# A change to a kernel

A Trainium2 kernel in raw Bass. Each change is traced through the code before it is run; then its result is given, and at the end why.

## The inputs

From the reference program:

~~~python
D_MODEL = 1024
BATCH = 1
SEQ = 512
DEPTH = 2
GRID_W = 64
CTX_LEN = 256
MIX_WIDTH = D_MODEL
F_GROUPS = 4
F_CH = MIX_WIDTH // 2 // F_GROUPS
F_WIDTH = F_GROUPS * F_CH
H_DIFF = 4
DH = MIX_WIDTH // 2 // H_DIFF // 2
DV = 2 * DH
QK_WIDTH = H_DIFF * 2 * DH
ATT_WIDTH = H_DIFF * DV
F0 = 0
Q0 = F0 + F_WIDTH
K0 = Q0 + QK_WIDTH
V0 = K0 + QK_WIDTH
G0 = V0 + ATT_WIDTH
EVEN_IN = G0 + MIX_WIDTH
CONV_WIDTH = MIX_WIDTH
CONV_K = 3
ODD_IN = 4 * CONV_WIDTH
N_EVEN = (DEPTH + 1) // 2
N_ODD = DEPTH // 2
ROPE_BASE = 10000.0
Q_BLOCK = 128
EPS = 1e-6
ATTN_SCALE = DH ** -0.5
HEAD_DIM = 64
A_HEADS = 8
A_KV = 2
B_HEADS = 8
B_KV = 2
C_HEADS = 16
D_FF = 2816
WINDOW = 128
NA_KH = 8
NA_KW = 16
ROPE_THETA = 10000.0
EVEN_IN_2 = (A_HEADS + 2 * A_KV + B_HEADS + 2 * B_KV) * HEAD_DIM
EVEN_OUT = (A_HEADS + B_HEADS) * HEAD_DIM
ODD_IN_2 = 3 * C_HEADS * HEAD_DIM
ODD_OUT = C_HEADS * HEAD_DIM
NEG_INF = -1e30
_drawn_inputs = setup_inputs
def setup_inputs(seed=0):
    out = dict(first_inputs(seed))
    for name, value in second_inputs(seed + 1).items():
        if name != "x":
            out[name + "_2"] = value
    return out
def setup_inputs(seed=0):
    import zlib
    import numpy as np
    out = dict(_drawn_inputs(seed))
    spreads = {}
    factors = {'even_q_norm': 8.0,
     'even_k_norm': 8.0,
     'even_lambda_q1': 8.0,
     'even_subln': 6.927,
     'mix_norm_2': 2.692,
     'a_q_norm_2': 8.0,
     'a_k_norm_2': 8.0,
     'b_sink_2': 64.0,
     'c_rel_bias_2': 7.107}
    for name, (base, spread) in spreads.items():
        noise = np.random.default_rng([zlib.crc32(name.encode()), seed]).standard_normal(out[name].shape)
        drawn = base * np.exp(spread * noise) if base else spread * noise
        out[name] = __import__('jax').numpy.asarray(drawn.astype(out[name].dtype))
    for name, factor in factors.items():
        out[name] = (out[name] * factor).astype(out[name].dtype)
    return out
~~~

## The kernel

This version passes the check below. Parts that the changes do not touch are left out, as marked.

~~~python
import math
from contextlib import ExitStack
import concourse.bass as bass
from concourse import mybir
import numpy as np
P = 128
F32 = mybir.dt.float32
F32R = mybir.dt.float32r
ALU = mybir.AluOpType
ACT = mybir.ActivationFunctionType
AX = mybir.AxisListType
D = 1024
TOK = 512
# ... lines 14 to 24 left out
RAW = 4
# ... lines 26 to 34 left out
RAW0, SPL0 = {}, {}
# ... lines 36 to 49 left out
NVEC = _c
# ... lines 51 to 64 left out
def calls_before(c, what):
    return sum(1 for x in CALLS[:c] if (x[2] is not None if what == "norm" else x[4]))
# ... lines 67 to 74 stand in the diff
def inner(ap):
    return ap[:, 0:3 * P].rearrange("p (c r) -> p c r", r=ROWS)
# ... lines 77 to 82 left out
def in_two(ap):
    return ap.rearrange("p (a b) -> p a b", b=P)
def build(nc, wstream, vecs, lams, xt, ctxt, cmat, rope, dft, wmask, nmask, nbias, out):
    with ExitStack() as ctx:
        def sb(name, shape, dt=F32):
            return ctx.enter_context(nc.sbuf_tensor(name, shape, dt))
        def sem(name):
            return ctx.enter_context(nc.semaphore(name))
# ... lines 91 to 95 left out
        vec = sb("vec", [P, NVEC])
        mat = sb("mat", [P, 5, P])
        rt = sb("rt", [P, 4, TOK])
        tb = sb("tb", [P, 8, TOK])
        nb = sb("nb", [P, 5, TOK])
        par = sb("par", [P, 120])
# ... lines 102 to 105 left out
        pb = ctx.enter_context(nc.psum_tensor("pb", [P, 8, 512], F32))
# ... lines 107 to 118 left out
        FAB = [[area(22528 + 2048 * b + 1024 * s, 4, 256) for s in range(2)] for b in range(2)]
# ... lines 120 to 124 left out
        PTA = [[area(3072 * b + 1536 * s, 6, 2 * P) for s in range(2)] for b in range(2)]
        YA = [area(6144 + 4096 * s, KT, TOK) for s in range(2)]
        H = [area(4096 * s, KT, TOK) for s in range(2)]
# ... lines 128 to 133 left out
        E_PT = [[area(4096 * b + 2048 * s, 4, TOK) for s in range(2)] for b in range(2)]
        Y2 = [area(22528 + 4096 * s, KT, TOK) for s in range(2)]
        O_V = ar[:, 8192:17408].rearrange("p (z k q c) -> p z k q c", z=18, k=4, q=2)
        O_Y = [[ar[:, 8192 + 1024 * hp + TOK * s:8192 + 1024 * hp + TOK * (s + 1)] for hp in range(KT)] for s in range(2)]
        O_QK = [[[area(2048 * b + 1024 * w + 512 * s, 1, TOK)[:, 0, :] for s in range(2)]
                 for w in range(2)] for b in range(2)]
        O_PT = [[area((4096, 25600)[side] + 2048 * s, 4, TOK) for s in range(2)] for side in range(2)]
        O_H = [area(17408 + 4096 * s, KT, TOK) for s in range(2)]
        O_P = [tb[:, :, :].rearrange("p a b -> p (a b)")[:, 3 * P * i:3 * P * (i + 1)] for i in range(10)]
        def bias_buffer(hp):
            if hp % 2:
                return nb[:, 0:2, :].rearrange("p a b -> p (a b)")[:, 0:6 * P]
            return rt[:, 2:4, :].rearrange("p a b -> p (a b)")[:, 2 * P:8 * P]
# ... lines 147 to 153 stand in the diff
            return tiny[:, 32 + u:33 + u]
        C_WIN = tb[:, 3, 0:KT * 38].rearrange("p (k c) -> p k c", k=KT)
        S_BANKS = ((0, 1), (4, 5))
        T_BANKS = (3, 6, 7)
        def turned(n):
            w, side = divmod(n, 2)
# ... lines 160 to 169 left out
        def turn_place_b(n, width):
            bank, first, _ = turned(n)
# ... lines 172 to 175 left out
        VALUE_BANKS = (7, 6)
# ... lines 177 to 190 left out
        def weights(part, n, t=0):
# ... lines 192 to 200 left out
        VA_BANKS = (0, 1, 2, 4, 5, 3)
# ... lines 202 to 209 left out
        RING0 = COUNT["ada0"] // RAW
        GATE2 = 26
# ... lines 212 to 220 stand in the diff
        s_raw = [sem(f"raw_loaded{i}") for i in range(RAW)]
        s_apart = sem("first_output_group_loaded")
# ... lines 223 to 230 left out
        s_ada = sem("ada_groups_multiplied")
        s_ev = sem("banks_evacuated")
        s_ld = {n: sem("loaded_" + n) for n in ("vec", "mat", "x", "ctx", "rope", "rope2", "dft", "dftc", "x2", "wmask", "lams",
# ... lines 234 to 237 left out
        s_par = sem("params_ready")
# ... lines 239 to 263 left out
        bt = {n: sem("attn2_" + n) for n in ("s", "mx", "e", "sink", "r", "p", "t", "hi", "lo", "o", "yhi", "ylo")}
        ct = {n: sem("attn3_" + n) for n in ("s", "mx", "e", "p", "t", "hi", "lo", "o", "yhi", "y0", "ylo", "qk_hi", "bm", "r")}
        ht = {n: sem("conv_" + n) for n in ("s", "yhi", "ylo")}
# ... lines 267 to 271 left out
        TILE0, tiles = {}, 0
# ... lines 273 to 310 left out
        def _(sp):
            def free(seg, back, t=0):
                if seg == "ada1":
                    sp.wait_ge(s_ada, t * RAW + (COUNT["ada0"] + back + 1))
                else:
                    sp.wait_ge(s_split, t * RAW + (SPL0[seg] + back + 1))
            def load(g, j):
# ... lines 318 to 329 stand in the diff
                if seg == "ada0":
                    continue
# ... lines 332 to 334 left out
                for j in range(RAW):
                    if n == 1:
# ... lines 337 to 343 stand in the diff
                            many = GATE2 - GATE2 % RAW + (RAW if j < GATE2 % RAW else 0)
                        free(before, many - RAW + j)
# ... lines 346 to 348 left out
                if seg == "ada1":
                    sp.wait_ge(s_qm, 12)
                    sp.dma_start(APART, wstream[RAW0["even_out"]]).then_inc(s_apart, 16)
# ... lines 352 to 355 left out
                elif groups > RAW:
                    with sp.Fori(1, groups // RAW) as t:
# ... lines 358 to 363 left out
                        load(RAW0[seg] + groups + j, j)
                if seg == "even_out":
# ... lines 366 to 371 stand in the diff
                                     wstream[g:g + 2].rearrange("g p c -> p g c")).then_inc(s_gate2[p], 16)
        @block.gpsimd
        def _(pool):
            pool.memset(still[:, :], 0.0).then_inc(s_still, 1)
            pool.wait_ge(s_still, 1)
            def split(g, n, t=0, guard=True, pairs=False, after=None):
# ... lines 378 to 388 left out
                pool.tensor_tensor(lo, src, hi.bitcast(F32), ALU.subtract).then_inc(s_split, 1)
            masks = rt[:, 0:3, :].rearrange("p a b -> p (a b)")
            def split_half(g, n, half, nth):
                j, cols = n % RAW, slice(half * TOK, (half + 1) * TOK)
# ... lines 393 to 407 left out
                ins = pool.tensor_tensor(lo, raw[:, j, cols], hi.bitcast(F32), ALU.subtract)
                ins.then_inc(s_split if half == 1 else s_first, 1)
            def split_apart(half):
                cols = slice(half * TOK, (half + 1) * TOK)
# ... lines 412 to 422 left out
                ins = pool.tensor_tensor(w_lo[:, 0, cols], APART[:, cols], w_hi[:, 0, cols].bitcast(F32), ALU.subtract)
# ... lines 424 to 434 left out
            def bias_mask(w):
                hp, j = divmod(w, 4)
# ... lines 437 to 446 left out
            for seg, groups in SEGMENTS:
# ... lines 448 to 499 left out
                if seg == "odd2_qk":
                    pool.wait_ge(s_ld["nmask"], 16)
# ... lines 502 to 530 left out
        def _(pe):
            def arrived(n, t=0):
                pe.wait_ge(s_split, t + (n + 1))
            def bank_free(tile_no, t=0):
                if not (isinstance(t, int) and tile_no + t < 4):
                    pe.wait_ge(s_ev, t + (tile_no - 3))
            def group(bank, n, rhs, ready=None, t=0, kn=KT, k0=0, first=True, last=True,
                      middle=None):
                arrived(n, t)
                for k in range(kn):
# ... lines 541 to 544 left out
                    for i, (a, b) in enumerate(PASSES):
                        mm = pe.matmul(pb[:, bank, :], weights(a, n, t)[:, k * P:(k + 1) * P], rhs(b, k0 + k),
# ... lines 547 to 560 stand in the diff
                            bank_free(tile_no + i)
                            if halves:
                                pe.wait_ge(s_first, i + 1)
                            else:
                                arrived(n + i)
                        step(i, k, 0)
                        step(i, k, 1)
                    h_ready(norm)(k)
                    for i in range(many):
                        step(i, k, 2)
                for i in range(many):
                    if halves:
                        arrived(n + i)
                    for k in range(KT // 2, KT):
                        h_ready(norm)(k)
                        for q in range(3):
                            mm = step(i, k, q)
                    mm.then_inc(s_group, 1)
            def sum_squares_late(norm, bank=7, between=None):
# ... lines 580 to 584 left out
                pe.matmul(pb[:, bank, :], ones, sq[(KT - 1) % 2], start=False, stop=True).then_inc(ns["ss"], 1)
            def sum_squares_twice(norm, bank=7):
                pe.wait_ge(ns["ah"], norm0(norm, "ah") + 1)
                pe.wait_ge(s_ones, 1)
                pe.matmul(pb[:, bank, :], ones_r[:, :], acc_parts[0], start=True, stop=False)
                pe.wait_ge(ns["al"], norm0(norm, "al") + 1)
                pe.matmul(pb[:, bank, :], ones_r[:, :], acc_parts[1], start=False, stop=True).then_inc(ns["ss"], 1)
            def sum_squares(norm, bank=7, n=TOK):
                pe.wait_ge(ns["acc"], norm0(norm, "acc") + KT)
                pe.matmul(pb[:, bank, 0:n], ones, acc[:, 0:n], start=True, stop=True).then_inc(ns["ss"], 1)
            def h_ready(norm, part="lo"):
                return lambda k: pe.wait_ge(ns[part], norm0(norm, part) + k + 1)
# ... lines 597 to 620 stand in the diff
                    g = RAW0["ada1"] + i
                    pe.wait_ge(s_raw[g % RAW], ring_count(g))
# ... lines 623 to 628 left out
                    mm.then_inc(s_ada, 1)
            def second_gate(p):
                pe.wait_ge(s_gate2[p], 16)
                for i in (GATE2 + 2 * p, GATE2 + 2 * p + 1):
# ... lines 633 to 636 left out
                    mm.then_inc(s_ada, 1)
            def fold_rows(src, bank, first=0):
                for q in range(4):
                    mm = pe.matmul(pb[:, bank, first + 8 * q:first + 8 * q + 8], src[:, q * P:(q + 1) * P], fold, start=True, stop=True)
                mm.then_inc(s_turned, 1)
# ... lines 642 to 648 stand in the diff
                return pe.matmul(pb[:, i, :], weights(a, i)[:, k * P:(k + 1) * P], HA[b][:, k, 0:TOK],
                                 start=(k == 0 and q == 0), stop=(k == KT - 1 and q == 2))
            def gate_column(k, between_parts=None):
                h_ready("n0", "hi")(k)
                for i in range(EARLY):
                    if k == 0:
                        pe.wait_ge(s_first, i + 1)
                    if k == KT // 2:
                        arrived(i)
                    gate_step(i, k, 0)
                    gate_step(i, k, 1)
                if between_parts:
                    between_parts()
                h_ready("n0")(k)
                for i in range(EARLY):
                    gate_step(i, k, 2)
            def fold_second_half():
                pe.wait_ge(s_row, 2)
                pe.wait_ge(s_par, 1)
# ... lines 668 to 679 stand in the diff
                for k in range(6, KT):
                    h_ready("n0")(k)
# ... lines 682 to 684 left out
            for m in range(EARLY, 8):
                bank_free(TILE0["gate_in"] + m)
                group(m % 4, SPL0["gate_in"] + m, lambda b, k: HA[b][:, k, 0:TOK],
                      middle=(lambda: sum_squares("n0c", 6, CTX)) if m == 3 else None)
# ... lines 689 to 795 left out
            def scores_a(u):
# ... lines 797 to 800 left out
                for i, (a, b) in enumerate(PASSES):
                    for n0, n1, bank in ((0, TOK, 4), (TOK, KEYS, 5)):
                        for m in range(2):
                            rows = slice(64 * m, 64 * m + 64)
# ... lines 805 to 900 left out
            sum_squares_late("n1", 2, between=lambda: second_gate(0))
            for p in range(1, 3):
                second_gate(p)
# ... lines 904 to 910 stand in the diff
                for j in range(4):
                    bank_free(TILE0["odd_in"] + j, t * 4)
                    group(j, SPL0["odd_in"] + j, lambda b, k: H[b][:, k, :], None, t * 4)
            for m in range(8):
                bank_free(TILE0["odd_out"] + m)
                group(m % 4, SPL0["odd_out"] + m, lambda b, k: YO[b][:, k, :],
                      (lambda k: pe.wait_ge(ht["ylo"], k + 1)) if m == 0 else None)
            def ffn(name):
                n0, t0, norm, i = SPL0[name], TILE0[name], FFN_X[name], FFN_NUM[name]
                for j in range(4):
                    bank_free(t0 + j)
                    group(j, n0 + j, lambda b, k: H[b][:, k, :], h_ready(norm) if j == 0 else None,
# ... lines 923 to 957 left out
            def scores_b(w):
# ... lines 959 to 964 left out
                for q, (a, b) in enumerate(PASSES):
                    for side in range(2):
                        rows = slice(64 * side, 64 * side + 64)
# ... lines 968 to 1070 left out
            def scores_c(w):
                hp, j = divmod(w, 4)
                if w >= 1:
                    pe.wait_ge(ct["mx"], 2 * w)
                pe.wait_ge(s_ev, TILE0["odd2_qk"] + 2 * hp + 2)
                first, step = NEAR[j]
                qq, kk = O_QK[hp % 2]
                for i, (a, b) in enumerate(PASSES):
                    for side in range(2):
                        rows = slice(64 * side, 64 * side + 64)
                        mm = pe.matmul(in_two(pb[:, C_BANKS[side], 0:2 * P]), qq[a][rows, j * P:(j + 1) * P],
                                       blocks(kk[b][rows, :], first, step), start=(i == 0), stop=(i == 2))
                        if i == 2:
                            mm.then_inc(ct["s"], 1)
            def turn_c(w):
                for side in range(2):
                    n = 2 * w + side
                    pe.wait_ge(ct["p"], n + 1)
# ... lines 1089 to 1111 stand in the diff
                    pe.wait_ge(s_ev, TILE0["odd2_qk"] + (m - 1 if m > 1 else -4))
                    arrived(SPL0["odd2_qk"] + m)
                    if m == 0:
                        pe.wait_ge(ns["lo"], norm0("n6", "lo") + KT)
                for k in (2 * piece, 2 * piece + 1):
                    for i, (a, b) in enumerate(PASSES):
# ... lines 1118 to 1121 left out
            def out_c(m, k):
                n = SPL0["odd2_out"] + m
                if k == 0:
                    if m < 2:
                        pe.wait_ge(s_ev, TILE0["odd2_qk"] + 15 + m)
# ... lines 1127 to 1133 stand in the diff
                if k == KT - 1:
                    mm.then_inc(s_group, 1)
# ... lines 1136 to 1161 left out
        def _(act):
            act.dma_start(vec[:, :], vecs).then_inc(s_ld["vec"], 16)
            act.dma_start(x[:, :, :], xt).then_inc(s_ld["x"], 16)
            act.dma_start(mat[:, :, :], cmat).then_inc(s_ld["mat"], 16)
# ... lines 1166 to 1169 left out
            def norm_rstd(norm, bank=7, n=TOK, dst=rstd):
# ... lines 1171 to 1176 left out
                act.activation(dst[:, 0:n], sd[:, 0:n], ACT.Exp, scale=-0.5).then_inc(ns["rs"], 1)
            def norm_hi(norm, k, dst, t_in, shift=None):
                act.wait_ge(ns["t"], norm0(norm, "t") + k + 1)
                if shift is None:
                    act.activation(dst, t_in, ACT.Copy).then_inc(ns["hi"], 1)
                else:
                    act.activation(dst, t_in, ACT.Identity, bias=shift).then_inc(ns["hi"], 1)
# ... lines 1184 to 1187 left out
            act.wait_ge(s_ld["vec"], 16)
            act.wait_ge(s_czero, 2)
            act.activation(c_win[:, :, 7:8],
                           vec[:, VEC["cv"]:VEC["cv"] + 16].rearrange("p (k c) -> p k c", c=2)[:, :, 0:1],
                           ACT.Silu).then_inc(s_cwin, 1)
            act.activation(C_WIN[:, :, 6:8], vec[:, VEC["cv"]:VEC["cv"] + 16].rearrange("p (k c) -> p k c", c=2),
                           ACT.Silu).then_inc(s_csil, 1)
            act.preload_act_table_set(LN_EXP)
            act.wait_ge(s_ld["x"], 16)
            for k in range(KT):
                norm_square("n0", k, x[:, k, :])
# ... lines 1199 to 1205 stand in the diff
                if half:
                    act.dma_start(tb[:, 4:8, :].rearrange("p a b -> p (a b)"), ctxt).then_inc(s_ld["ctx"], 16)
                act.wait_ge(s_xr, 4 + 4 * half)
                act.wait_ge(s_par, half + 1)
                for k in range(4 * half, 4 * half + 4):
                    scale, shift = par[:, 16 + k:17 + k], par[:, 32 + k:33 + k]
# ... lines 1212 to 1217 left out
            act.wait_ge(s_ld["ctx"], 16)
# ... lines 1219 to 1227 left out
            act.dma_start(rt[:, :, :], rope).then_inc(s_ld["rope"], 16)
            act.wait_ge(ns["lo"], norm0("n0c", "lo") + 8)
            act.dma_start(nb[:, 0, 0:256], dft[:, 2048:2304]).then_inc(s_ld["dftc"], 16)
            act.dma_start(tb[:, 0:4, :].rearrange("p a b -> p (a b)"), dft[:, 0:2048]).then_inc(s_ld["dft"], 16)
            for m in range(3, 8):
                gate_silu(m)
                if m == 3:
                    act.wait_ge(s_ld["dftc"], 16)
                    act.activation(DFTC[0], nb[:, 0, 0:256], ACT.Copy).then_inc(s_dft_hi, 1)
                if m in (4, 5):
                    act.wait_ge(s_ld["dft"], 16)
# ... lines 1239 to 1241 left out
            for m in range(6):
                if m < 4:
# ... lines 1244 to 1246 left out
                    act.activation(FU[m % 2][0], pb[:, m % 4, :], ACT.Copy).then_inc(s_fu_hi, 1)
                if 1 <= m < 5:
                    g = m - 1
                    for half in range(2):
# ... lines 1251 to 1253 left out
                        act.activation(FAB[g % 2][0][:, 2 * half:2 * half + 2, :].rearrange("p a b -> p (a b)"),
                                       pb[:, 4 + half, :], ACT.Copy).then_inc(s_fab_hi, 1)
# ... lines 1256 to 1258 left out
            def qk_rotate(c, bank):
                out = rotated(c)
                for i in range(4):
                    to, of = 32 * i, 32 * (i ^ 1)
# ... lines 1263 to 1380 left out
            def hi_tiles(norm, shift=None, permute=False):
                for k in range(KT):
# ... lines 1383 to 1386 left out
                    dst, src = H[0][:, k, :], pb[:, 5 + k % 2, :] if norm == "n1" else tb[:, k % 2, :]
                    if permute:
                        dst, src = col_order(O_H[0][:, k, :]), by_column(src)
# ... lines 1390 to 1397 left out
            hi_tiles("n1", 56)
# ... lines 1399 to 1403 left out
                act.activation(tile(YO[0], t), tb[:, 6, :], ACT.Copy).then_inc(ht["yhi"], 1)
# ... lines 1405 to 1439 left out
            def v_hi(i):
                act.wait_ge(s_vt, i + 1)
                act.wait_ge(s_zero, 2 * (i + 1))
                for side in range(2):
                    cols = slice(64 * side, 64 * side + 64)
# ... lines 1445 to 1483 left out
            act.dma_start(rt[:, 0:3, :].rearrange("p a b -> p (a b)")[:, 0:8 * P], nmask)\
                .then_inc(s_ld["nmask"], 16)
# ... lines 1486 to 1500 left out
            def load_bias(hp):
                act.dma_start(bias_buffer(hp).rearrange("p (h c) -> p h c", h=2),
                              nbias[2 * hp:2 * hp + 2].rearrange("h p c -> p h c")).then_inc(s_nb[hp % 2], 16)
            def qk_hi(m):
                i, w = divmod(m, 2)
                if i >= 2:
                    act.wait_ge(ct["s"], 8 * (i - 1))
                act.wait_ge(s_group, SPL0["odd2_qk"] + m + 1)
                act.activation(O_QK[i % 2][w][0], pb[:, m % 2, :], ACT.Copy, scale=-SCALE if w == 0 else 1.0)\
                    .then_inc(ct["qk_hi"], 1)
# ... lines 1511 to 1513 left out
            qk_hi(1)
# ... lines 1515 to 1528 stand in the diff
                    for side in range(2):
                        p, col = O_P[2 * (v % 5) + side][:, 0:2 * P], 40 + 2 * (v % 4) + side
                        act.activation(p, p, ACT.Copy, scale=tiny[:, col:col + 1]).then_inc(ct["p"], 1)
# ... lines 1532 to 1542 stand in the diff
                    hp, j = divmod(w, 4)
                    for side in range(2):
                        act.wait_ge(ct["mx"], 2 * w + side + 1)
                        p, col = O_P[2 * (w % 5) + side][:, 0:2 * P], 2 * (w % 4) + side
                        act.activation(p, p, ACT.Exp, scale=-1.0, bias=tiny[:, 8 + col:9 + col],
                                       accum_out=tiny[:, 16 + col:17 + col]).then_inc(ct["e"], 1)
                    if j == 3 and hp + 2 < 8:
                        load_bias(hp + 2)
# ... lines 1551 to 1557 left out
        def _(dve):
            chain = [0]
            def link(ins):
                chain[0] += 1
                ins.then_inc(s_dve, 1)
                dve.wait_ge(s_dve, chain[0])
# ... lines 1564 to 1574 left out
            dve.wait_ge(s_ld["vec"], 16)
            dve.tensor_scalar(tiny[:, 48:56], vec[:, VEC["sink"]:VEC["sink"] + 8], -1.0, None, ALU.mult).then_inc(s_sinks, 1)
            dve.wait_ge(s_sinks, 1)
            dve.wait_ge(s_ld["x"], 16)
            for k in range(KT):
                norm_add("n0", k)
            dve.wait_ge(s_ld["mat"], 16)
            dve.tensor_copy(ones_r[:, :], ones).then_inc(s_ones, 1)
            dve.tensor_reduce(fold, ident.rearrange("p (c q) -> p q c", c=4)[:, 0:8, :], AX.X, ALU.add)\
                .then_inc(s_fold, 1)
            def by_chunk(ap):
                return ap.rearrange("p (c q) -> p c q", q=4)
# ... lines 1587 to 1599 stand in the diff
                    dve.wait_ge(ns["lo"], norm0(norm, "lo") + k - 1)
                dve.scalar_tensor_tensor(t_buf, src, scale, rs, ALU.mult, ALU.mult).then_inc(ns["t"], 1)
            def norm_lo(norm, k, dst_lo, dst_hi, t_buf, shift=None):
                dve.wait_ge(ns["hi"], norm0(norm, "hi") + k + 1)
                if shift is None:
                    dve.wait_ge(ns["t"], norm0(norm, "t") + k + 1)
                    dve.tensor_tensor(dst_lo, t_buf, dst_hi, ALU.subtract).then_inc(ns["lo"], 1)
                else:
                    dve.wait_ge(ns["t"], norm0(norm, "t") + k + 1)
                    dve.scalar_tensor_tensor(dst_lo, t_buf, shift, dst_hi, ALU.add, ALU.subtract)\
                        .then_inc(ns["lo"], 1)
            def n0_even(k):
                if k >= 2:
                    dve.wait_ge(ns["lo"], k - 1)
                dve.tensor_scalar(pb[:, 6, :], x[:, k, :], par[:, 16 + k:17 + k], par[:, 32 + k:33 + k],
                                  ALU.mult, ALU.add).then_inc(s_even, 1)
            def n0_lo(k):
                dve.wait_ge(s_odd if k % 2 else s_even, k // 2 + 1)
                dve.wait_ge(ns["hi"], k + 1)
                dve.tensor_tensor(HA[1][:, k, 0:TOK], pb[:, 6 + k % 2, :], HA[0][:, k, 0:TOK].bitcast(F32),
# ... lines 1620 to 1626 stand in the diff
                dve.wait_ge(s_xr, 4 + 4 * half)
# ... lines 1628 to 1651 left out
            dve.tensor_tensor(DFTC[1], nb[:, 0, 0:256], DFTC[0].bitcast(F32), ALU.subtract).then_inc(s_dft_lo, 1)
# ... lines 1653 to 1657 left out
            for m in range(6):
# ... lines 1659 to 1664 left out
                if 1 <= m < 5:
                    g = m - 1
                    for half in range(2):
                        dve.wait_ge(s_fab_hi, 2 * g + half + 1)
                        dst = [FAB[g % 2][s][:, 2 * half:2 * half + 2, :].rearrange("p a b -> p (a b)")
# ... lines 1670 to 1746 left out
            def v_part_lo(n):
                t = V_ORDER[n]
                bank = VA_BANKS[t]
# ... lines 1750 to 1762 left out
            def turned_lo(v, half):
                cols = slice((v % 2) * P, (v % 2) * P + P)
                dst = [PTA[v // 2 % 2][part][:, 3 * half:3 * half + 3, cols] for part in range(2)]
# ... lines 1766 to 1837 left out
            def tail(norm, seg, groups_per_tile, group0, tile0, scale, permute=False, bank0=0, banks=None):
# ... lines 1839 to 1843 left out
                for m in range(8):
# ... lines 1845 to 1848 left out
                    if norm == "n6":
# ... lines 1850 to 1854 left out
                        for side in range(2):
                            ins = dve.scalar_tensor_tensor(edges(H[1][:, m, :])[:, side], edge_columns(x[:, m, :])[:, side],
# ... lines 1857 to 1894 left out
            norm_tiles("n1", lambda k: par[:, 64 + k:65 + k], lambda k: par[:, 56 + k:57 + k])
# ... lines 1896 to 1973 left out
            def v_lo(i):
                dve.wait_ge(s_vhi, 6 + 2 * i + 2)
                for side in range(2):
                    cols = slice(64 * side, 64 * side + 64)
# ... lines 1978 to 1986 left out
            for w in range(32 + 6):
# ... lines 1988 to 2018 left out
                for s in half_side(w - 1):
                    if s % 4 == 3:
                        head = s // 4
                        dve.wait_ge(bt["yhi"], head + 1)
                        dve.tensor_tensor(Y2[1][:, head, :], pb[:, 2, :], Y2[0][:, head, :].bitcast(F32),
                                          ALU.subtract).then_inc(bt["ylo"], 1)
                for v in pair_late(w):
                    j = v % 4
                    c0, cs = (0, 4) if v < 16 else (chunks_of(j)[0], len(chunks_of(j)))
                    for side in range(2):
                        n = 2 * v + side
                        dst = [E_PT[side][part][:, c0:c0 + cs, j * P:(j + 1) * P] for part in range(2)]
                        dve.wait_ge(bt["hi"], 2 * v + 2 if v >= 16 and j in (0, 3) else n + 1)
                        dve.tensor_tensor(dst[1], turn_place_b(n, cs * P).rearrange("p (a b) -> p a b", a=cs),
                                          dst[0].bitcast(F32), ALU.subtract).then_inc(bt["lo"], 1)
# ... lines 2034 to 2036 left out
            def v_rows_lo(half):
                for t in range(4):
                    dve.wait_ge(s_vhi, 10 + 4 * half + t + 1)
                    dst = [O_V[:, 8 * half + 2:8 * half + 10, t, s, :] for s in range(2)]
                    dve.scalar_tensor_tensor(dst[1], pb[:, 4 * half + t, :].rearrange("p (z c) -> p z c", z=8),
                                             rcol[:, t:t + 1], dst[0].bitcast(F32), ALU.mult, ALU.subtract)\
# ... lines 2043 to 2045 left out
            def qk_lo(m):
                i, w = divmod(m, 2)
                dve.wait_ge(ct["qk_hi"], m + 1)
                dve.scalar_tensor_tensor(O_QK[i % 2][w][1], pb[:, m % 2, :], -SCALE if w == 0 else 1.0,
                                         O_QK[i % 2][w][0].bitcast(F32), ALU.mult, ALU.subtract)\
                    .then_inc(s_ev, 1)
            qk_lo(0)
            qk_lo(1)
# ... lines 2054 to 2073 stand in the diff
                    dve.wait_ge(ct["s"], 2 * w + 2)
                    dve.wait_ge(ct["bm"], 2 * w + 2)
                    for side in range(2):
                        p = O_P[2 * (w % 5) + side][:, 0:n]
                        dve.tensor_tensor_reduce(p, pb[:, C_BANKS[side], 0:n], p, 1.0, 3.0e38, ALU.add, ALU.min,
                                                 tiny[:, 8 + c + side:9 + c + side]).then_inc(ct["mx"], 1)
                if 2 <= w < 34:
# ... lines 2081 to 2087 stand in the diff
                if w < 32:
                    c = 2 * (w % 4)
                    dve.wait_ge(ct["e"], 2 * w + 2)
                    dve.reciprocal(tiny[:, 40 + c:42 + c], tiny[:, 16 + c:18 + c]).then_inc(ct["r"], 1)
# ... lines 2092 to 2110 left out
    half = DH // 2
# ... lines 2112 to 2120 left out
    norm = 1.0 / math.sqrt(TOK * P)
# ... lines 2122 to 2137 left out
def kernel(**inputs):
# ... lines 2139 to 2180 left out
    def cols(v):
# ... lines 2182 to 2184 left out
    def rows(v):
# ... lines 2186 to 2215 left out
~~~

## The check

Each version is built for the chip and then run in the instruction-level simulator with its race detector on. The run must end, and the outputs must be finite and agree with the reference within bounds. A version can fail by a data race, a semaphore race, a deadlock, NaN or inf, wrong values, a read of memory that it has not written, or a refusal by the build. The simulator fills memory that was never written with NaN and refuses most reads of bytes that still belong to an earlier tile.

## Change 1, to the kernel above

~~~diff
--- before.py
+++ after.py
@@ -67,8 +67,9 @@
 def chunks_of(j):
     return [k for k in (j - 1, j, j + 1) if 0 <= k < 4]
 NEAR = ((0, DH), (DH, P), (3 * DH, P), (5 * DH, DH))
-NEAR_CHUNKS = (slice(0, 4, 3), slice(0, 2), slice(1, 3), slice(2, 4))
-NEAR_VALUES = [[(0, 0, 2), (3, 0, 1), (1, 1, 2)], [(2, 2, 4), (1, 2, 3), (3, 3, 4)]]
+NEAR_CHUNKS = ((slice(0, 4, 3), slice(0, 2), slice(1, 3), slice(2, 4)),
+               (slice(1, 3), slice(2, 4), slice(0, 4, 3), slice(0, 2)))
+NEAR_VALUES = [[(0, slice(0, 2))], [(2, slice(2, 4)), (1, slice(1, 3)), (3, slice(0, 4, 3))]]
 def blocks(ap, first, step):
     block = ap[:, first:first + P]
     return bass.AP(block.tensor, block.offset, [block.ap[0], [step, 2], [1, P]])
@@ -147,7 +148,7 @@
         def pbuf(u):
             return tb[:, 3 * (u % 2):3 * (u % 2) + 3, :].rearrange("p a b -> p (a b)")
         fold = tiny[:, 56:64]
-        ADA_PAIRS = (0, 0, 0, 1, 1, 1, 1, 1, 1, 1, 1, 1, 1, 1, 1, 1)
+        ADA_PAIRS = (0, 0, 2, 1, 1, 1, 1, 1, 1, 1, 1, 1, 1, 1)
         V_ORDER = (3, 4, 2, 5, 0, 1)
         SUMS_AT = (9, 13, 17, 20)
         def sum0(u):
@@ -212,9 +213,10 @@
         GATE2_HOME = [flat(b) for b in (rt[:, :, :], tb[:, 0:4, :], tb[:, 4:8, :])]
         s_gate2 = [sem(f"second_gate_loaded{p}") for p in range(3)]
         ADA0 = [b.rearrange("p a b -> p (a b)") for b in (raw[:, 0:2, :], raw[:, 2:4, :], tb[:, 4:8, :], rt[:, :, :])]
-        ADA0_ORDER = (0, 1, 4, 5, 2, 3, 6, 7)
-        ADA0_PLACE = (0, 1, 2, 3, 2, 3, 2, 3)
+        ADA0_ORDER = (0, 1, 4, 5, 6, 7, 2, 3)
+        ADA0_PLACE = (2, 3, 0, 1, 2, 3, 2, 3)
         ADA0_USE = (1, 1, 1, 1, 2, 2, 3, 3)
+        FIRST_PART = 6
         EARLY = 3
         s_early = [sem(f"gate_first_half_loaded{j}") for j in range(EARLY)]
         s_ada0 = [sem(f"ada0_loaded{p}") for p in range(4)]
@@ -318,12 +320,12 @@
                 src = wstream[g] if isinstance(g, int) else wstream[bass.ds(g, 1)].rearrange("o p c -> p (o c)")
                 sp.dma_start(raw[:, j, :], src).then_inc(s_raw[j], 16)
             for i, p in enumerate(ADA0_ORDER):
-                if i == 4:
+                if i == FIRST_PART:
                     for j in range(EARLY):
-                        sp.wait_ge(s_ada, 2 * (j // 2) + 2)
+                        sp.wait_ge(s_ada, 2 * (j // 2) + 6)
                         sp.dma_start(raw[:, j, 0:TOK], wstream[RAW0["gate_in"] + j][:, 0:TOK]).then_inc(s_early[j], 16)
                 if i >= 4:
-                    sp.wait_ge(s_ada, 2 * (i - 2) + 2)
+                    sp.wait_ge(s_ada, 2 * (i - (4 if i < FIRST_PART else 2)) + 2)
                 sp.dma_start(ADA0[ADA0_PLACE[i]].rearrange("p (g c) -> p g c", g=2),
                              wstream[2 * p:2 * p + 2].rearrange("g p c -> p g c")).then_inc(s_ada0[ADA0_PLACE[i]], 16)
             for n, (seg, groups) in enumerate(SEGMENTS):
@@ -337,7 +339,7 @@
                         if j < EARLY:
                             sp.dma_start(raw[:, j, TOK:GW], wstream[RAW0[seg] + j][:, TOK:GW]).then_inc(s_raw[j], 16)
                             continue
-                        sp.wait_ge(s_ada, 4)
+                        sp.wait_ge(s_ada, 8)
                     else:
                         before, many = SEGMENTS[n - 1]
                         if before == "ada1":
@@ -366,6 +368,7 @@
                     sp.wait_ge(at["o"], 8)
                     sp.wait_ge(at["oad"], 4)
                     sp.wait_ge(s_split, SPL0["even_out"] + 1)
+                    sp.wait_ge(s_ld["x2"], 16)
                     for p in range(3):
                         g = RAW0["ada1"] + GATE2 + 2 * p
                         sp.dma_start(GATE2_HOME[p].rearrange("p (g c) -> p g c", g=2),
@@ -547,14 +550,12 @@
                                        start=(first and k == 0 and i == 0),
                                        stop=(last and k == kn - 1 and i == 2))
                 mm.then_inc(s_group, 1)
-            def side_by_side(many, tile_no, n, rhs, norm, halves=False, extra=None):
+            def side_by_side(many, tile_no, n, rhs, norm, halves=False):
                 def step(i, k, q):
                     a, b = HI_FIRST[q]
                     return pe.matmul(pb[:, i, :], weights(a, n + i)[:, k * P:(k + 1) * P], rhs(b, k),
                                      start=(k == 0 and q == 0), stop=(k == KT - 1 and q == 2))
                 for k in range(KT // 2):
-                    if extra and k == 2:
-                        extra()
                     h_ready(norm, "hi")(k)
                     for i in range(many):
                         if k == 0:
@@ -597,24 +598,27 @@
             def between(n):
                 pe.matmul(pb[:, 2, 0:n], ones, flat(mat[:, 0:4, :])[:, 0:n], start=True, stop=True)
             def ada0_pair(i):
-                p, bank = ADA0_ORDER[i], 0 if i < 4 else 3
+                p, bank = ADA0_ORDER[i], 0 if i < FIRST_PART else 3
                 place = ADA0_PLACE[i]
                 pe.wait_ge(s_ada0[place], 16 * ADA0_USE[i])
                 for c in range(4):
                     g, kk = 2 * p + c // 2, c % 2
                     k, q = 2 * (g % 4) + kk, g // 4
                     mm = pe.matmul(pb[32 * c:32 * c + 32, bank, :], C_WIN[:, k, 6 - 2 * q:38 - 2 * q],
-                                   ADA0[place][:, c * TOK:(c + 1) * TOK], start=(i % 4 == 0), stop=(i % 4 == 3))
+                                   ADA0[place][:, c * TOK:(c + 1) * TOK], start=(i in (0, FIRST_PART)), stop=(i in (FIRST_PART - 1, 7)))
                     if kk == 1:
                         mm.then_inc(s_ada, 1)
             pe.wait_ge(s_csil, 1)
-            for i in range(4):
+            for i in range(3):
                 ada0_pair(i)
+            sum_squares("n0")
+            ada0_pair(3)
+            ada0_pair(4)
             gains = vec[:, VEC["q_g"]:VEC["q_g"] + 4]
             pe.wait_ge(s_ld["mat"], 16)
             pe.matmul(pb[:, 5, 0:4], by_pairs, gains, start=True, stop=True)
             pe.matmul(pb[:, 5, 4:8], by_partners, gains, start=True, stop=True).then_inc(s_gains, 1)
-            sum_squares("n0")
+            ada0_pair(5)
             between(TOK)
             def ada_pair(u):
                 for i in (2 * u, 2 * u + 1):
@@ -642,7 +646,6 @@
             pe.wait_ge(s_row, 1)
             pe.wait_ge(s_fold, 1)
             fold_rows(tb[:, 2, :], 4)
-            ada0_pair(4)
             between(TOK)
             def gate_step(i, k, q):
                 a, b = HI_FIRST[q]
@@ -668,12 +671,11 @@
                 fold_rows(tb[:, 2, :], 4, 32)
             assert SPL0["gate_in"] == 0
             gate_column(0)
-            ada0_pair(5)
+            ada0_pair(6)
             gate_column(1)
-            ada0_pair(6)
             ada0_pair(7)
-            gate_column(2, fold_second_half)
-            gate_column(3)
+            gate_column(2)
+            gate_column(3, fold_second_half)
             gate_column(4)
             gate_column(5)
             for i in range(EARLY):
@@ -904,7 +906,8 @@
             def turn_second_gate():
                 pe.wait_ge(s_row, 4)
                 fold_rows(tb[:, 7, :], 7)
-            side_by_side(3, TILE0["odd_in"], SPL0["odd_in"], lambda b, k: H[b][:, k, :], "n1", extra=turn_second_gate)
+            side_by_side(3, TILE0["odd_in"], SPL0["odd_in"], lambda b, k: H[b][:, k, :], "n1")
+            turn_second_gate()
             bank_free(TILE0["odd_in"] + 3)
             group(3, SPL0["odd_in"] + 3, lambda b, k: H[b][:, k, :])
             with pe.Fori(1, 8) as t:
@@ -1089,23 +1092,23 @@
                     if side == 0 and w >= 2:
                         pe.wait_ge(ct["lo"], 2 * (w - 2) + 2)
                     for c in range(2):
-                        to = 1 - c if w % 4 == 0 else c
+                        to = 1 - c if w % 8 in (0, 6) else c
                         mm = pe.transpose(turn_place(w, side)[:, to * P:(to + 1) * P],
                                           O_P[2 * (w % 5) + side][:, c * P:(c + 1) * P], ident)
                     mm.then_inc(ct["t"], 1)
             def values_c(half, side):
                 hp, which = divmod(half, 2)
                 pe.wait_ge(ct["lo"], 4 * half + 2 + side + 1)
-                if side == 0 and half >= 2:
-                    pe.wait_ge(ct["ylo"], 2 * (half - 1))
-                for c, (k, q0, q1) in enumerate(NEAR_VALUES[which]):
-                    o0 = 2 * P * side + (q0 - 2 * which) * P
+                if which == 0 and hp >= 1:
+                    pe.wait_ge(ct["ylo"], 2 * (hp - 1) + side + 1)
+                for k, qs in NEAR_VALUES[which]:
                     for b in range(2):
-                        mm = pe.matmul(pb[:, VALUE_BANKS[half % 2], o0:o0 + (q1 - q0) * P],
+                        mm = pe.matmul(in_two(pb[:, VALUE_BANKS[side], :])[:, qs, :],
                                        O_V[:, 2 * hp + 2 + side, k, :, :].rearrange("p q c -> p (q c)"),
-                                       O_PT[side][b][:, k, q0 * P:q1 * P], start=(c == 0 and b == 0),
-                                       stop=(c == 2 and b == 1))
-                mm.then_inc(ct["o"], 1)
+                                       in_two(O_PT[side][b][:, (k + 2 * (hp % 2)) % 4, :])[:, qs, :],
+                                       start=(k == 0 and b == 0), stop=(k == 3 and b == 1))
+                if which == 1:
+                    mm.then_inc(ct["o"], 1)
             def qk_piece(n):
                 m, piece = divmod(n, 4)
                 if piece == 0:
@@ -1127,7 +1130,7 @@
                     else:
                         pe.wait_ge(ct["mx"], 64)
                     arrived(n)
-                pe.wait_ge(ct["ylo"], 4 * k + 4)
+                pe.wait_ge(ct["ylo"], 2 * k + 2)
                 for i, (a, b) in enumerate(PASSES):
                     mm = pe.matmul(pb[:, OUT_BANKS[m], :], weights(a, n)[:, k * P:(k + 1) * P], O_Y[b][k],
                                    start=(k == 0 and i == 0), stop=(k == KT - 1 and i == 2))
@@ -1199,7 +1202,7 @@
             act.wait_ge(s_dve, 1)
             norm_rstd("n0")
             for half in range(2):
-                act.wait_ge(s_ada, 8 + 8 * half)
+                act.wait_ge(s_ada, 16 if half else 2 * FIRST_PART)
                 if half:
                     act.wait_ge(s_turned, 1)
                 act.activation(tb[:, 2, :], pb[:, 3 * half, :], ACT.Copy).then_inc(s_row, 1)
@@ -1515,14 +1518,11 @@
             for w in range(32 + 5):
                 if w % 2 == 1 and (w + 3) // 2 < 16:
                     qk_hi((w + 3) // 2)
-                if w >= 6 and w % 2 == 0:
-                    half = (w - 6) // 2
-                    hp, which = divmod(half, 2)
-                    act.wait_ge(ct["o"], 2 * half + 2)
-                    for side in range(2):
-                        rows = slice(64 * side, 64 * side + 64)
-                        act.activation(O_Y[0][hp][rows, 2 * P * which:2 * P * (which + 1)],
-                                       pb[0:64, VALUE_BANKS[half % 2], 2 * P * side:2 * P * (side + 1)], ACT.Copy).then_inc(ct["yhi"], 1)
+                if w >= 7 and w % 4 in (3, 0):
+                    hp, side = (w - 7) // 4, (w - 7) % 4
+                    rows = slice(64 * side, 64 * side + 64)
+                    act.wait_ge(ct["o"], 2 * hp + side + 1)
+                    act.activation(O_Y[0][hp][rows, :], pb[0:64, VALUE_BANKS[side], :], ACT.Copy).then_inc(ct["yhi"], 1)
                 if 1 <= w < 33:
                     v = w - 1
                     act.wait_ge(ct["r"], v + 1)
@@ -1532,11 +1532,11 @@
                 if 2 <= w < 34:
                     v = w - 2
                     j = v % 4
-                    if v % 2 == 0 and v >= 4:
-                        act.wait_ge(ct["o"], 2 * (v // 2 - 1))
+                    if j == 0 and v >= 8:
+                        act.wait_ge(ct["o"], 2 * (v // 4 - 1))
                     for side in range(2):
                         act.wait_ge(ct["t"], 2 * v + 2)
-                        act.activation(O_PT[side][0][:, NEAR_CHUNKS[j], j * P:(j + 1) * P],
+                        act.activation(O_PT[side][0][:, NEAR_CHUNKS[v // 4 % 2][j], j * P:(j + 1) * P],
                                        in_two(turn_place(v, side)),
                                        ACT.Copy).then_inc(ct["hi"], 1)
                 if w < 32:
@@ -1587,13 +1587,16 @@
             ada_b, norm_g = VEC["ada_b"], VEC["norm_g"]
             def modulation(which, half):
                 both = pb[:, 4, 32 * half:32 * half + 32].rearrange("p (q c w) -> p w c q", q=4, w=2)
-                n = 4 * half
-                link(dve.tensor_tensor(par[:, 32 + 8 * which + n:36 + 8 * which + n], both[:, which, half],
-                                       vec[:, ada_b + n:ada_b + n + 4], ALU.add))
-                link(dve.tensor_tensor(pb[:, 5, 64:68], both[:, which, 2 + half],
-                                       vec[:, ada_b + 8 + n:ada_b + 12 + n], ALU.add))
-                dve.scalar_tensor_tensor(par[:, 16 + 8 * which + n:20 + 8 * which + n], pb[:, 5, 64:68], 1.0,
-                                         vec[:, norm_g + n:norm_g + n + 4], ALU.add, ALU.mult).then_inc(s_par, 1)
+                if half:
+                    dve.tensor_tensor(par[:, 36 + 8 * which:40 + 8 * which], both[:, which, 1],
+                                      vec[:, ada_b + 4:ada_b + 8], ALU.add).then_inc(s_par, 1)
+                else:
+                    link(dve.tensor_tensor(par[:, 32 + 8 * which:36 + 8 * which], both[:, which, 0],
+                                           vec[:, ada_b:ada_b + 4], ALU.add))
+                    link(dve.tensor_tensor(pb[:, 5, 64:72].rearrange("p (c q) -> p c q", q=4), both[:, which, 2:4],
+                                           vec[:, ada_b + 8:ada_b + 16].rearrange("p (c q) -> p c q", q=4), ALU.add))
+                    dve.scalar_tensor_tensor(par[:, 16 + 8 * which:24 + 8 * which], pb[:, 5, 64:72], 1.0,
+                                             vec[:, norm_g:norm_g + 8], ALU.add, ALU.mult).then_inc(s_par, 1)
                 dve.wait_ge(s_par, 2 * which + half + 1)
             def norm_now(norm, k, src, rs, scale, t_buf):
                 if k >= 2:
@@ -1620,7 +1623,7 @@
                                   ALU.subtract).then_inc(ns["lo"], 1)
             dve.wait_ge(ns["rs"], 1)
             for half in range(2):
-                for k in range(4 * half, 4 * half + 4):
+                for k in range(6 * half, 6 + 2 * half):
                     dve.tensor_tensor(x[:, k, :], x[:, k, :], rstd, ALU.mult).then_inc(s_xr, 1)
                 dve.wait_ge(s_turned, half + 1)
                 modulation(0, half)
@@ -2054,20 +2057,15 @@
             for w in range(32 + 5):
                 if w % 2 == 1 and (w + 3) // 2 < 16:
                     qk_lo((w + 3) // 2)
-                if w >= 6 and w % 2 == 0:
-                    half = (w - 6) // 2
-                    hp, which = divmod(half, 2)
-                    dve.wait_ge(ct["yhi"], 2 * half + 2)
-                    cols = slice(2 * P * which, 2 * P * (which + 1))
-                    for side in range(2):
-                        rows = slice(64 * side, 64 * side + 64)
-                        dve.tensor_tensor(nb[rows, 2, 2 * P * (half % 2):2 * P * (half % 2) + 2 * P], pb[0:64, VALUE_BANKS[half % 2], 2 * P * side:2 * P * (side + 1)],
-                                          O_Y[0][hp][rows, cols].bitcast(F32), ALU.subtract).then_inc(ct["y0"], 1)
-                    for side in range(2):
-                        rows = slice(64 * side, 64 * side + 64)
-                        dve.wait_ge(ct["y0"], 2 * half + side + 1)
-                        dve.tensor_tensor(O_Y[1][hp][rows, cols], pb[64:128, VALUE_BANKS[half % 2], 2 * P * side:2 * P * (side + 1)],
-                                          nb[rows, 2, 2 * P * (half % 2):2 * P * (half % 2) + 2 * P], ALU.add).then_inc(ct["ylo"], 1)
+                if w >= 7 and w % 4 in (3, 0):
+                    hp, side = (w - 7) // 4, (w - 7) % 4
+                    rows = slice(64 * side, 64 * side + 64)
+                    dve.wait_ge(ct["yhi"], 2 * hp + side + 1)
+                    dve.tensor_tensor(nb[rows, 2, :], pb[0:64, VALUE_BANKS[side], :], O_Y[0][hp][rows, :].bitcast(F32),
+                                      ALU.subtract).then_inc(ct["y0"], 1)
+                    dve.wait_ge(ct["y0"], 2 * hp + side + 1)
+                    dve.tensor_tensor(O_Y[1][hp][rows, :], pb[64:128, VALUE_BANKS[side], :], nb[rows, 2, :],
+                                      ALU.add).then_inc(ct["ylo"], 1)
                 if w < 32:
                     j, c = w % 4, 2 * (w % 4)
                     n = 2 * P
@@ -2081,7 +2079,7 @@
                     v = w - 2
                     j = v % 4
                     for side in range(2):
-                        dst = [O_PT[side][part][:, NEAR_CHUNKS[j], j * P:(j + 1) * P] for part in range(2)]
+                        dst = [O_PT[side][part][:, NEAR_CHUNKS[v // 4 % 2][j], j * P:(j + 1) * P] for part in range(2)]
                         dve.wait_ge(ct["hi"], 2 * v + 2)
                         dve.tensor_tensor(dst[1], in_two(turn_place(v, side)),
                                           dst[0].bitcast(F32), ALU.subtract).then_inc(ct["lo"], 1)
~~~

### Trace

1. The diff in order.
 - NEAR_CHUNKS and NEAR_VALUES: slot tables for O_PT, now two parities.
 - ADA_PAIRS: 16 entries become 14.
 - ADA0_ORDER/PLACE and FIRST_PART=6: the first loads into raw, tb[:,4:8] and rt, with s_ada and s_ada0.
 - SP waits: s_ada for raw slots, and a new s_ld["x2"] wait before the GATE2 loads.
 - side_by_side loses extra; turn_second_gate (tb[:,7], bank 7) moves after it.
 - ada0_pair: banks 0 and 3, PE order, and fold_second_half moves to column 3.
 - turn_c, values_c, out_c: banks 7 and 6, ct["o"], ct["ylo"].
 - ACT: s_ada 12/16, yhi and hi loops. DVE: modulation, x scaling 6+2, y0/ylo, lo.

2. Places. Pairs 0..7 use places 2,3,0,1,2,3,2,3 with uses 1,1,1,1,2,2,3,3. Is a buffer overwritten while PE reads it? Each pair adds 2 to s_ada. Load i=4 (place 2) waits 2*(4-4)+2=2, which is pair 0 done. i=5 waits 4, pair 1. i=6 waits 2*(6-2)+2=10, pair 4. i=7 waits 12, pair 5. Raw slots 0 and 1 wait 6 (pair 2, raw 0:2), slot 2 waits 8 (pair 3), and slot 3 has `sp.wait_ge(s_ada, 8)`. All match. Use counts per place are 1, 2, 3 in order, and reloads follow consumption, so no s_ada0 wait can be met by a wrong increment.

3. Accumulation. Bank 0 takes pairs 0..5, start at i=0, stop at 5; bank 3 takes 6 and 7. Between pairs 0 and 5 PE writes banks 7 (`sum_squares`) and 5 (gains), so bank 0's written-bits are untouched. The four c outputs lie in separate quadrants, each with its own start. ACT reads bank 0 after s_ada 12 = six pairs and bank 3 after 16.

4. Modulation. With q = g//4, order (0,1,4,5,6,7) gives quarters 0,2,3; (2,3) gives quarter 1. Half 0 reads `both[:, which, 0]` and `both[:, which, 2:4]`; half 1 reads `both[:, which, 1]`. pb[:,5,64:72] as (c q) is ordered quarter 2 then 3, matching vec 8:16 and norm_g 0:8. Only one PSUM input per instruction. Each branch adds s_par once, so `2 * which + half + 1` holds.

5. x scaling: DVE does k 0..5, then 6..7. ACT waits s_xr 4 then 8, while s_xr reaches 6 then 8. Each wait covers the tiles that follow it.

6. Can fold_second_half deadlock? ACT's second row waits s_ada 16, so pairs 6 and 7, issued after columns 0 and 1, which need only half-0 tiles. The fold sits after hi(3) and before lo(3), and column 2 needs lo(2). ACT's half 0 makes hi(0..3). DVE's own loop for lo(2) is left out; if it lies in half 0, as n0_even/n0_lo suggest, there is no cycle. Bank 3's later gate group comes after the fold's `s_row, 2` wait in PE order.

7. ADA_PAIRS sums to 2+11=13 as before (26 groups, matching GATE2). Its use is left out, so whether an index 14 or 15 is taken is not decidable here. Two pairs at entry 2 are 4 groups, the ring's RAW=4.

8. The x2 wait: the DMA that raises s_ld["x2"] is left out. By its name it reloads the residual, which the tail before n1 would need in any case; no printed line makes it depend on the gate loads.

9. turn_second_gate now follows three s_group increments. A later writer of tb[:,7] or bank 7 could matter, as could a DVE wait on s_turned inside norm_tiles; those lines are left out. The printed conv line uses tb[:,6]. The folded columns come from groups 26..31, a gate, which odd_in's normalised input does not visibly need. No printed conflict.

10. Part C slots. For odd hp the slot is chunk+2 mod 4. j=0: chunks 0,3 become 2,1 = slice(1,3); w%8=4 gives to=c, so c=0 (chunk 3) goes to slot 1 and c=1 to slot 2. j=1: slots 2,3, to=c. j=2: chunks 1,2 become 3,0, slice(0,4,3); w%8=6 swaps, so c=0 goes to slot 3. j=3: slots 0,1. Even hp is as before, swap at w%8=0. values_c reads (k+2)%4: k=0 slot 2 at q0,1; k=2 slot 0 at q2,3; k=1 slot 3 at q1,2; k=3 slot 1 at q0,3. Each was written for that hp.

11. Values accumulation. k=0,b=0 starts with q0,1; the Trainium skill's PSUM page says this clears bits over the whole 2 KiB bank. k=2 then overwrites q2,3 where bits are clear; b=1, k=1 and k=3 add. Every column receives two chunks times two parts. `mm.then_inc(ct["o"], 1)` follows the last. Waits: half 1 side 0 needs lo 4+2+1=7, which is v=3 side 0. Correct.

12. Bank reuse. hp=1 side 1 waits ylo 2, the reader of bank 6 at hp=0; hp=7 side 0 waits 13. The first use of bank 6 is earlier than before, but the lo wait puts it after DVE's v_rows_lo reads and, through hi, after ACT's.

13. O_PT overwrite: the per-step o wait was removed. At each column j even and odd hp use disjoint slots, so the hazard is hp against hp-2. v=8 waits o>=2 (hp 0 both sides); v=28 waits 12 (hp up to 5). DVE's lo write follows hi. Closed.

14. Evacuation. w=7,8 give hp 0 sides 0,1; w=35,36 give hp 7, inside range(37). yhi waits o 2hp+side+1; o is 16 in all. nb[rows,2,:] is reused across hp: the next y0 waits yhi, from o, from values_c that waited ylo of hp-1 on that side, so the overwrite is ordered. O_Y[hp] covers z=2hp,2hp+1, the values of hp-1; o>=2hp+1 proves them read. out_c waits ylo 2k+2, 16 at k=7.

15. Does the earlier side 0 evacuation deadlock? ACT at w=4hp+7 needs values_c(2hp+1,0) before turn_c(4hp+6). The old ACT at 4hp+8 needed side 1 before turn_c(4hp+7). If PE staggers the sides by one step, the margin is the same; that PE loop is left out. Values for the next hp, side 1, need ylo from DVE w=4hp+8, whose inputs are scores through 4hp+7, already issued by then in such a schedule.

16. Weighing: every printed count, slot and bank closes. The riskiest new access is the hi write into O_PT with fewer waits, closed by `act.wait_ge(ct["o"], 2 * (v // 4 - 1))` and the parity tables. Residual risk is deadlock or a race in left-out schedules (steps 6, 9, 15) and the ADA_PAIRS index. The forecast is a pass.

Verdict before the run: it passes the check (chance of passing: 75 in 100).

### Result

The version failed with a data race.

~~~text
RaceCondition: Single-core race (core 0)
READ(mat) without proper synchronization with prior op WRITE(mat) that updates loaded_mat to 16, but this READ only waited on loaded_mat >= 0. The prior op is SDMA packets on HWDGE queue of Activation (qActDynamicHW) engines 0,1,2,3,4,5,6,7,8,9,10,11,12,13,14,15 (#2 on engine 0).
Prior Instruction I-9807 : ACT DMACopy out=[dt.float32@mat_set:[[640, 128], [1, 640]]] in=[dt.float32@cmat_set:[[640, 128], [1, 640]]] queue=qActDynamicHW mode=Copy oob_is_err=True cce_op=AluOpType.bypass single_packet=False ant_dge_precooked=True  update:S[loaded_mat]+=16
Current Instruction I-2030 :  PE Matmult wait:S[norm_acc]>=8 out=[dt.float32@pb_set+3584:[[4096, 128], [1, 512]]] in=[dt.float32@nb_set+1024:[[2560, 128], [1, 512]], dt.float32@mat_set+128:[[640, 128], [1, 128]]] start_tensor_calc=True stop_tensor_calc=True tile_size=(128, 128) tile_position=(0, 0)  update:S[norm_ss]++1
~~~

## Trying a fix

The message names a PE matmul that reads `mat` at offset 128 while having waited only on loaded_mat >= 0; the writer is ACT's load of `cmat`, which raises loaded_mat by 16. Output offset 3584 is 7 * 512, bank 7, and its wait is norm_acc >= 8, so this is `sum_squares("n0")` reading `ones`. The change moved that call above `pe.wait_ge(s_ld["mat"], 16)`; before, the call stood below it. `norm_acc` covers only the sums over `x`, and DVE's own wait for `mat` follows all eight `norm_add` calls. PE needs the 16 before `sum_squares("n0")`. Moving the existing wait there also covers `by_pairs`, `by_partners` and `between`, which follow. Pairs 0 to 2 keep their place ahead of it, since `C_WIN` and `ADA0` need no `mat`. No other printed `mat` read moved ahead of the wait.

~~~diff
--- before.py
+++ after.py
@@ -612,9 +612,9 @@
             for i in range(3):
                 ada0_pair(i)
+            pe.wait_ge(s_ld["mat"], 16)
             sum_squares("n0")
             ada0_pair(3)
             ada0_pair(4)
             gains = vec[:, VEC["q_g"]:VEC["q_g"] + 4]
-            pe.wait_ge(s_ld["mat"], 16)
             pe.matmul(pb[:, 5, 0:4], by_pairs, gains, start=True, stop=True)
             pe.matmul(pb[:, 5, 4:8], by_partners, gains, start=True, stop=True).then_inc(s_gains, 1)
~~~

The wait for all 16 increments now precedes PE's first read of `mat`, and later reads follow in program order. ACT issues that load before any printed wait on PE, so moving the wait adds no cycle. No semaphore count, bank or place changes. The remaining risk is a second fault hidden by this early one: the shorter `ADA_PAIRS`, the `x2` wait or the left-out loop around `values_c`. A pass is more likely than not. Chance of passing: 83 in 100.

The patched version passed the check.

The pass confirms that the missing wait was the fault and that no second one lay behind it in the check; the patched version was not run on a chip. The patch cures the race and keeps the early `sum_squares("n0")`. It gives up one freedom: pairs 3 and 4, which read no `mat`, now also stand behind the load. Moving the call below the wait's old place would serve too, but takes back its earlier position.

## Why change 1 failed

The Trainium skill's DMA page gives the rule: only the full completion count shows that the data has landed. Before the change, PE's own wait for `mat` stood ahead of the call in program order and protected the read of `ones`. `s_csil` is no substitute: ACT raises it after the DMA was issued, and issue is not completion. A chip could therefore read stale bytes in `ones` and get a wrong sum; how often that would happen was not measured.

The trace in hindsight. Step 3 listed `sum_squares` among the PE work between the pairs but looked only at its output, bank 7. It did not check the operands. No step listed the waits that the call now precedes, and step 1 reduced the move to "PE order".

The printed lines were enough to suspect it: the hunk shows the call added above `pe.wait_ge(s_ld["mat"], 16)` and removed from below it, and the definition of `sum_squares` shows a wait on `ns["acc"]` alone beside a read of `ones`. The line that defines `ones` is left out, but DVE waits for `s_ld["mat"]` directly before its own `dve.tensor_copy(ones_r[:, :], ones)`, and the message shows the operand at `mat_set+128`.

Step 16's claim that every printed count, slot and bank closes left out the constants loaded by DMA, and it named the `O_PT` write as the riskiest access. It also placed the remaining risk of a race in left-out schedules, while this race lay in a printed hunk. The slot and bank recounts of steps 2, 3 and 10 hold.

To carry over. When an instruction is moved earlier on an engine, list every wait it passes and, for each operand it reads, constants loaded by DMA included, find a wait (for a compute writer, a wait or an explicit drain) that still covers the completion of its writer, which for a DMA is the full count. That wait or drain may stand on this engine, or on another engine whose later signal this one waits for.
